# A change to a kernel

A Trainium2 kernel in Tile. Each change is traced through the code before it is run; then its result is given, and at the end why.

## The inputs

From the reference program:

~~~python
D_MODEL = 1024
BATCH = 1
SEQ = 256
DEPTH = 2
DEC_BATCH = 1
DEC_SEQ = 1024
PAST_LEN = 512
GRID_W = 64
HEAD_DIM = 64
MIX_WIDTH = D_MODEL
A_WIDTH = MIX_WIDTH // 2
A_HEADS = A_WIDTH // HEAD_DIM
B_WIDTH = MIX_WIDTH - A_WIDTH
POOL_WINDOWS = (2, 4, 8, 16)
B_GROUPS = len(POOL_WINDOWS)
B_GROUP_DIM = B_WIDTH // B_GROUPS
NA_ROWS = 8
NA_COLS = 16
NA_QCOLS = 16
NA_SPAN = NA_QCOLS + NA_COLS
C_HEADS = MIX_WIDTH // HEAD_DIM
C_KV_HEADS = 4
C_Q_WIDTH = C_HEADS * HEAD_DIM
C_KV_WIDTH = C_KV_HEADS * HEAD_DIM
C_WINDOW = 128
C_BLOCK = 128
FFN_HIDDEN = -(-8 * D_MODEL // (3 * 256)) * 256
N_AB_LAYERS = (DEPTH + 1) // 2
N_C_LAYERS = DEPTH // 2
ROPE_BASE = 10000.0
ROPE_AXIS_DIM = HEAD_DIM // 2
EPS = 1e-6
NEG_INF = -1e30
kernel_name = 'hybrid_diffusion_natten_pool_swa_step'
_drawn_inputs = setup_inputs
def setup_inputs(seed: int = 0) -> dict:
    key = jax.random.key(seed)
    ks = jax.random.split(key, 24)
    def nrm(k, shape, scale):
        return jax.random.normal(k, shape, jnp.float32) * scale
    return {
        'x_prompt': nrm(ks[0], (BATCH, SEQ, D_MODEL), 1.0),
        'x_sample': nrm(ks[1], (DEC_BATCH, DEC_SEQ, D_MODEL), 1.0),
        'cache_a_k': nrm(ks[2], (DEC_BATCH, N_AB_LAYERS, PAST_LEN, A_HEADS, HEAD_DIM), 1.0),
        'cache_a_v': nrm(ks[3], (DEC_BATCH, N_AB_LAYERS, PAST_LEN, A_HEADS, HEAD_DIM), 1.0),
        'cache_c_k': nrm(ks[4], (DEC_BATCH, N_C_LAYERS, PAST_LEN, C_KV_HEADS, HEAD_DIM), 1.0),
        'cache_c_v': nrm(ks[5], (DEC_BATCH, N_C_LAYERS, PAST_LEN, C_KV_HEADS, HEAD_DIM), 1.0),
        'c': nrm(ks[6], (DEC_BATCH, D_MODEL), 1.0),
        'c_ctx': nrm(ks[7], (D_MODEL,), 1.0),
        'w_mod': nrm(ks[8], (DEPTH, D_MODEL, 6 * D_MODEL), D_MODEL ** -0.5),
        'b_mod': nrm(ks[9], (DEPTH, 6 * D_MODEL), 0.02),
        'norm_mix': 1.0 + nrm(ks[10], (DEPTH, D_MODEL), 0.05),
        'norm_ffn': 1.0 + nrm(ks[11], (DEPTH, D_MODEL), 0.05),
        'w_in_ab': nrm(ks[12], (N_AB_LAYERS, D_MODEL, 3 * A_WIDTH + B_WIDTH), D_MODEL ** -0.5),
        'rpb_a': nrm(ks[13], (N_AB_LAYERS, A_HEADS, 2 * NA_ROWS - 1, 2 * NA_COLS - 1), 0.5),
        'w_pool': nrm(ks[14], (N_AB_LAYERS, B_GROUPS, B_GROUP_DIM, B_GROUP_DIM), B_GROUP_DIM ** -0.5),
        'pool_scale': 1.0 + nrm(ks[15], (N_AB_LAYERS, B_WIDTH), 0.05),
        'w_out_ab': nrm(ks[16], (N_AB_LAYERS, MIX_WIDTH, D_MODEL), MIX_WIDTH ** -0.5),
        'w_in_c': nrm(ks[17], (N_C_LAYERS, D_MODEL, C_Q_WIDTH + 2 * C_KV_WIDTH), D_MODEL ** -0.5),
        'sink_c': nrm(ks[18], (N_C_LAYERS, C_HEADS), 1.0),
        'w_out_c': nrm(ks[19], (N_C_LAYERS, C_Q_WIDTH, D_MODEL), C_Q_WIDTH ** -0.5),
        'w_gate_up': nrm(ks[20], (DEPTH, D_MODEL, 2 * FFN_HIDDEN), D_MODEL ** -0.5),
        'w_down': nrm(ks[21], (DEPTH, FFN_HIDDEN, D_MODEL), FFN_HIDDEN ** -0.5),
        'norm_final': 1.0 + nrm(ks[22], (D_MODEL,), 0.05),
    }
def setup_inputs(seed=0):
    import zlib
    import numpy as np
    out = dict(_drawn_inputs(seed))
    spreads = {}
    factors = {'rpb_a': 2.751, 'sink_c': 8.0}
    for name, (base, spread) in spreads.items():
        noise = np.random.default_rng([zlib.crc32(name.encode()), seed]).standard_normal(out[name].shape)
        drawn = base * np.exp(spread * noise) if base else spread * noise
        out[name] = jnp.asarray(drawn.astype(out[name].dtype))
    for name, factor in factors.items():
        out[name] = (out[name] * factor).astype(out[name].dtype)
    return out
~~~

## The kernel

This version passes the check below. Parts that the changes do not touch are left out, as marked.

~~~python
from contextlib import ExitStack
import numpy as np
import concourse.bass as bass
import concourse.tile as tile
from concourse import mybir
from concourse._compat import with_exitstack
F32 = mybir.dt.float32
F32R = mybir.dt.float32r
BF = mybir.dt.bfloat16
AF = mybir.ActivationFunctionType
OP = mybir.AluOpType
AX = mybir.AxisListType
PSUM = bass.MemoryType.PSUM
# ... lines 14 to 20 left out
HID = 2816
NHC = HID // 128
# ... lines 23 to 26 left out
SHIFT = 48
BIG = 3e38
NEG = -1e30
TB = [(0, 512), (512, 512), (1024, 256)]
# ... lines 31 to 37 left out
def mod_consts():
# ... lines 39 to 68 left out
    for g, w in enumerate(WINDOWS):
        tt = np.concatenate([np.arange(8), np.arange(PROMPT - 8, PROMPT)])
        n = np.clip(tt - w // 2 + w, 0, PROMPT) - np.clip(tt - w // 2, 0, PROMPT)
        cnt[g] = (1.0 / n).astype(np.float32).reshape(2, 8)
    return {"mask_a": mask_a.reshape(128, 6 * 384), "mask_c": mask_c, "rope": rope.reshape(128, 2 * LAT),
            "cnt": cnt.reshape(1, 64), "ident": np.eye(128, dtype=np.float32)}
def units(w):
    k, n = w.shape
    return w.reshape(k // 128, 128, n // 128, 128).transpose(2, 1, 0, 3).reshape(n // 128, 128, k)
def lay_out(x):
    f = {k: np.asarray(v) for k, v in x.items()}
    o = {}
    o["xt"] = np.concatenate([f["x_sample"][0].T, f["x_prompt"][0].T], 1).reshape(8, 128, TOK).transpose(1, 0, 2)
    o["kca"] = f["cache_a_k"][0, 0].reshape(PAST, 512).T
    o["vca"] = f["cache_a_v"][0, 0].reshape(4, 128, 512).transpose(1, 0, 2)
    o["kcc"] = f["cache_c_k"][0, 0].reshape(PAST, 256).T
    o["vcc"] = f["cache_c_v"][0, 0].reshape(4, 128, 256).transpose(1, 0, 2)
    o["cond"] = np.stack([f["c"][0], f["c_ctx"]], 0).reshape(2, 8, 128).transpose(2, 1, 0)
    o["w_mod"] = f["w_mod"].reshape(2, 8, 128, 12, 512).transpose(0, 3, 1, 2, 4)
    o["b_mod"] = f["b_mod"].reshape(2, 48, 128).transpose(2, 0, 1)
    o["norms"] = np.stack([f["norm_mix"][0], f["norm_ffn"][0], f["norm_mix"][1], f["norm_ffn"][1],
                           f["norm_final"]], 0).reshape(5, 8, 128).transpose(2, 0, 1)
    o["w_in_ab"] = units(f["w_in_ab"][0])
    o["w_out_ab"] = units(f["w_out_ab"][0])
    wc = f["w_in_c"][0]
    heads = np.array(HEADS).reshape(-1)
    o["w_in_c"] = units(np.concatenate([wc[:, :1024].reshape(D, CH, 64)[:, heads].reshape(D, 1024), wc[:, 1024:]], 1))
    o["w_out_c"] = units(f["w_out_c"][0].reshape(CH, 64, D)[heads].reshape(1024, D))
# ... lines 97 to 104 stand in the diff
    rp = np.zeros((AH, 23, 63), np.float32)
    rp[:, 4:19, 16:47] = f["rpb_a"][0]
    o["rpb"] = rp.reshape(4, 2, 23, 63).transpose(0, 2, 1, 3)
    o["sink"] = f["sink_c"][:, heads]
    o.update(mod_consts())
    return {k: np.ascontiguousarray(v) for k, v in o.items()}
@with_exitstack
def hybrid_step(ctx: ExitStack, tc: tile.TileContext, I: dict, O: list):
    nc = tc.nc
    pe, act, dve, pool, sp = nc.tensor, nc.scalar, nc.vector, nc.gpsimd, nc.sync
    ctx.enter_context(tc.manual_schedule())
    y_out, ak_out, av_out, ck_out, cv_out = O
    consts = ctx.enter_context(tc.tile_pool(name="consts", bufs=1))
    dr = ctx.enter_context(tc.tile_pool(name="dr", bufs=1, space=DRAM))
    rawp = ctx.enter_context(tc.tile_pool(name="raw", bufs=2))
    apool = ctx.enter_context(tc.tile_pool(name="apool", bufs=1))
    def open_pool(name, bufs=1, side=None, space=None):
        es = ExitStack()
        kw = dict(name=name, bufs=bufs, reuse_waits="tile")
        if side:
            kw["side"] = side
        if space is not None:
            kw["space"] = space
        p = es.enter_context(tc.tile_pool(**kw))
# ... lines 129 to 135 stand in the diff
    dve.memset(ones, 1.0)
    eps = consts.tile([128, 1], F32, name="eps")
    dve.memset(eps, EPS)
    cond_raw = consts.tile([128, 8, 2], F32, name="cond_raw")
    sp.dma_start(cond_raw, I["cond"])
# ... lines 141 to 143 left out
    act.activation(cond_raw, cond_raw, AF.Silu)
    dve.tensor_copy(cond[:, :, 0:2], cond_raw)
    bmod = consts.tile([128, 2, 48], F32, name="bmod")
    sp.dma_start(bmod, I["b_mod"])
    norms = consts.tile([128, 5, 8], F32, name="norms")
    sp.dma_start(norms, I["norms"])
    pscale = consts.tile([128, 4], F32, name="pscale")
    sinkt = consts.tile([128, CH], F32, name="sinkt")
    modv = consts.tile([128, 2, 48, 2], F32, name="modv")
    moda = consts.tile([128, 2, 2, 8, 2], F32, name="moda")
    shd = consts.tile([128, 2, 4], F32, name="shd")
    def slab(ti, j):
        p, n = apool if j == 0 or ti == 0 else bpool, TB[ti][1]
        pad = SHIFT if ti == 2 else 0
        t = p.tile([128, 8 * n + (64 if pad else 0)], F32R, name=f"A{ti}{j}")
        return t[:, pad:pad + 8 * n].rearrange("p (i c n) -> p i c n", i=2, c=4)
    class Acts:
        def __init__(self, ti):
            self.ti, self.t = ti, {}
# ... lines 163 to 168 left out
    class Background:
        def __init__(self):
            self.q = []
        def add(self, key, f, ready=0):
            self.q.append((key, ready, f))
        def space(self, key, n):
            for _ in range(n):
                self.add(key, lambda: None)
        def step(self, n=1, now=1 << 30):
            for _ in range(n):
                if not self.q or self.q[0][1] > now or self.q.pop(0)[2]():
                    return
        def need(self, key):
            while any(e[0] == key for e in self.q):
                self.q.pop(0)[2]()
        def flush(self):
            while self.q:
                self.q.pop(0)[2]()
    bg = Background()
    class Weights:
        def __init__(self, jobs, on_pool=()):
            self.on_pool, self.p, self.early, self.xraw, self.st = on_pool, None, None, None, None
            self.raws, self.units, self.hl, self.raw = [], [], {}, {}
            self.live = {"r": 0, "x": 0}
            pairs = [i for i, j in enumerate(jobs) if isinstance(j, tuple)]
            for i, j in enumerate(jobs):
                if not isinstance(j, tuple):
                    self.units.append(("u", len(self.raws)))
                    self.raws.append((j, "r"))
                elif i == pairs[0]:
                    r = []
# ... lines 200 to 206 stand in the diff
            self.load()
        def load(self):
            while self.nl < len(self.raws):
                ap, k = self.raws[self.nl]
                if self.live[k] == {"r": 2, "x": 1}[k] or (k == "x" and self.xraw is None):
                    return
                r = (rawp if k == "r" else self.xraw).tile([128, 1024], F32, name="wraw" if k == "r" else "wrawx")
                sp.dma_start(r, ap)
# ... lines 215 to 217 left out
        def free(self, r):
            self.raw.pop(r)
            self.live[self.raws[r][1]] -= 1
            self.load()
        def make(self):
# ... lines 223 to 227 left out
            if kind == "U":
                src = u
            elif kind == "A":
                src = self.st
                pool.tensor_tensor(src[:, 512:1024], u[:, 0:512], u[:, 512:1024], op=OP.add)
                pool.tensor_tensor(src[:, 0:512], g[:, 0:512], src[:, 512:1024], op=OP.subtract)
            elif kind == "B":
                pool.tensor_tensor(g[:, 0:512], g[:, 0:512], u[:, 0:512], op=OP.subtract)
                pool.tensor_tensor(g[:, 512:1024], g[:, 512:1024], self.st[:, 0:512], op=OP.add)
            if self.ns == 0 and self.early is not None:
                h = self.early.tile([128, 2, 1024], F32R, name="whl0")
            else:
                h = self.p.tile([128, 2, 1024], F32R, name="whl", bufs=4)
# ... lines 241 to 252 left out
        def take(self, n):
            i = self.pos
            self.pos += n
            self.split(i + n - 1)
            return [(j, self.hl.pop(j)) for j in range(i, i + n)]
        def done(self, i):
            self.split(i + 4)
    def dense_k(ps, w, A, ti, k):
        n = TB[ti][1]
        bg.need((ti, k))
        wh, wl = w[:, 0, 128 * k:128 * k + 128], w[:, 1, 128 * k:128 * k + 128]
        pe.matmul(ps[:, :n], wh, A[ti].part(0, k), start=(k == 0), stop=False)
        pe.matmul(ps[:, :n], wh, A[ti].part(1, k), start=False, stop=False)
        pe.matmul(ps[:, :n], wl, A[ti].part(0, k), start=False, stop=(k == 7))
    def dense(ps, w, A, ti):
        for k in range(8):
            dense_k(ps, w, A, ti, k)
    def mod_load(p, l, j, k, n, bufs):
        t = p.tile([128, n, 512], F32, name="wmod", bufs=bufs)
        sp.dma_start(t, I["w_mod"][l, j, k:k + n].rearrange("k p c -> p k c"))
        return t
    def mod_done(l, j, v):
        o = modv[:, l, 4 * j:4 * j + 4, :]
        dve.tensor_tensor(o, v, bmod[:, l, 4 * j:4 * j + 4, None].to_broadcast([128, 4, 2]), op=OP.add)
        six, half = j // 2, j % 2
        if six in (1, 4):
            k = six // 4
            g = norms[:, 2 * l + k, 4 * half:4 * half + 4, None].to_broadcast([128, 4, 2])
            dve.scalar_tensor_tensor(moda[:, l, k, 4 * half:4 * half + 4, :], o, 1.0, g, op0=OP.add, op1=OP.mult)
    def mod_now(l, j, ts):
        ps = ps_tile()
        for k in range(8):
            i = (0, 2, 1, 3)[k % 4]
            pe.matmul(ps[32 * i:32 * i + 32, :], cond[:, k, :], ts[k // 4][:, k % 4], start=(k < 4), stop=(k >= 4),
                      tile_position=(0, 32 * i))
        s = npool.tile([128, 512], F32, name="s2", bufs=3)
        act.activation(s, ps, AF.Copy)
        pt = ps_tile()
        for b in range(4):
            pe.transpose(pt[:, 128 * b:128 * b + 128], s[:, 128 * b:128 * b + 128], ident)
# ... lines 293 to 298 stand in the diff
            self.tiles = [(l, j, k) for l, j in jobs for k in range(8)]
            self.loaded, self.pos, self.nl = {}, 0, 0
            self.pending = []
            self.load(bufs)
        def load(self, upto):
# ... lines 304 to 306 left out
        def step(self):
            if self.pending:
                f = self.pending.pop(0)
                if f:
                    f()
                return True
            if self.pos >= len(self.tiles):
                return False
            l, j, k = self.tiles[self.pos]
            t = self.loaded.pop(self.pos)[:, 0]
            if k == 0:
                self.acc = [(self.sums or npool).tile([128, 512], F32, name="nacc", bufs=2) for _ in range(2)]
            for c, a in enumerate(self.acc):
                if k == 0:
                    dve.tensor_scalar(a, t, cond_raw[:, k, c:c + 1], 0.0, op0=OP.mult, op1=OP.add)
                else:
                    dve.scalar_tensor_tensor(a, t, cond_raw[:, k, c:c + 1], a, op0=OP.mult, op1=OP.add)
# ... lines 324 to 342 stand in the diff
    def mvec(l, six, k, c):
        return modv[:, l, 8 * six + k, c:c + 1]
    class Norm:
        def __init__(self, n):
            self.n = n
            self.acc = None
        def feed(self, xc, eng=pool):
            n = self.n
            if self.acc is None:
                self.acc = npool.tile([128, 512], F32, name="nacc", bufs=2)
                act.activation(self.acc[:, :n], xc, AF.Square)
            else:
                s = npool.tile([128, 512], F32, name="s2", bufs=3)
                act.activation(s[:, :n], xc, AF.Square)
                eng.tensor_tensor(self.acc[:, :n], self.acc[:, :n], s[:, :n], op=OP.add)
        def finish_a(self):
            nb = self.n // 128
            ps = ps_tile()
            for b in range(nb):
                pe.matmul(ps[:, b:b + 1], self.acc[:, 128 * b:128 * b + 128], ones[:, 0:1], start=True, stop=True)
            r = self.r = npool.tile([128, 32], F32, name="nr", bufs=2)
            act.activation(r[:, 0:nb], ps[:, 0:nb], AF.Sqrt, bias=eps, scale=1.0 / D)
            dve.reciprocal(r[:, 4:4 + nb], r[:, 0:nb])
            return True
        def finish_b(self):
            self.rstd = ps_tile()
            for b in range(self.n // 128):
                pe.transpose(self.rstd[:, 128 * b:128 * b + 128], self.r[:, 4 + b:5 + b].to_broadcast([128, 128]), ident)
    def norm_tasks(nm, x_of, l, k, ti, A, space=(0, 0)):
        n = TB[ti][1]
        c_ = COND[ti]
        t = {}
        def apply(c):
            if c < 8:
                t[c] = npool.tile([128, 512], F32, name="s2", bufs=3)
                dve.scalar_tensor_tensor(t[c][:, :n], x_of(c), moda[:, l, k, c, c_:c_ + 1], nm.rstd[:, :n],
                                         op0=OP.mult, op1=OP.mult)
                act.activation(A[ti].part(0, c), t[c][:, :n], AF.Identity, bias=mvec(l, 3 * k, c, c_))
            if c > 0:
                dve.scalar_tensor_tensor(A[ti].part(1, c - 1), t.pop(c - 1)[:, :n], mvec(l, 3 * k, c - 1, c_),
                                         A[ti].part(0, c - 1).bitcast(F32), op0=OP.add, op1=OP.subtract)
        def alloc():
            A[ti] = Acts(ti)
            return nm.finish_a()
        bg.space((ti, 0), space[0])
        bg.add((ti, 0), alloc)
        bg.space((ti, 0), space[1])
        bg.add((ti, 0), nm.finish_b)
        for c in range(9):
            bg.add((ti, max(c - 1, 0)), lambda c=c: apply(c))
    def new_x(p, ti):
        if ti < 2:
            return [p.tile([128, 512], F32, name=f"x{ti}_{c}") for c in range(8)]
        t = [p.tile([128, 4, 256], F32, name=f"x2_{i}") for i in range(2)]
        return [t[c // 4][:, c % 4, :] for c in range(8)]
    def norm_parts(nm, x, l, ti, A, g2):
        n, c_ = TB[ti][1], COND[ti]
        xc = lambda c: x[ti][c]
        def scaled(c):
            dve.scalar_tensor_tensor(xc(c), xc(c), moda[:, l, 1, c, c_:c_ + 1], nm.rstd[:, :n], op0=OP.mult, op1=OP.mult)
        def high(c):
            act.activation(A[ti].part(0, c), xc(c), AF.Identity, bias=mvec(l, 3, c, c_))
        def low(c):
            dve.scalar_tensor_tensor(A[ti].part(1, c), xc(c), mvec(l, 3, c, c_), A[ti].part(0, c).bitcast(F32),
                                     op0=OP.add, op1=OP.subtract)
        def apply(c):
            if c < 8:
                scaled(c)
                high(c)
            if c > 0:
                low(c - 1)
        def two(hi, lo, src, eng=pool):
            act.activation(hi, src, AF.Copy)
            eng.tensor_tensor(lo, src, hi.bitcast(F32), op=OP.subtract)
        def alloc():
            A[ti] = Acts(ti)
            return nm.finish_a()
        tasks = [alloc, nm.finish_b]
# ... lines 421 to 454 stand in the diff
            self.bias, self.sink = bias, sink
    class Order:
        def __init__(self, lag, **slots):
            self.lag = lag
            self.free = {k: [0] * n for k, n in slots.items()}
            self.t = {e: 0 for e in (pe, act, dve, pool)}
            self.wait, self.ready = [], []
        def add(self, prio, on, emit, after=(), take=(), give=()):
            s = {"prio": prio, "on": on, "emit": emit, "after": list(after), "take": take, "give": give, "end": None}
            self.wait.append(s)
            return s
        def run(self):
            lag = self.lag
            while self.wait or self.ready:
                for s in [s for s in self.wait if all(d["end"] is not None for d in s["after"])]:
# ... lines 470 to 472 left out
                for s in self.ready:
                    if any(len(self.free[k]) < s["take"].count(k) for k in s["take"]):
                        continue
                    own = None
                    for e, d in s["on"].items():
                        at = max([self.t[e]] + [x["end"] + (0 if e in x["on"] else lag) for x in s["after"]]
                                 + [sorted(self.free[k])[s["take"].count(k) - 1] for k in s["take"]])
                        if own is None or (at + d, at) < own[0]:
                            own = ((at + d, at), at, e, d)
                    _, at, e, d = own
                    if best is None or (at, s["prio"]) < best[0]:
                        best = ((at, s["prio"]), s, e, d)
                (at, _), s, e, d = best
# ... lines 486 to 495 left out
    def attention(p, us, NP, NT, NR, NB, lag, early, spare, bias_ns, lead):
        psS, c1 = attn_psum
        NU = len(us)
        S, P, M, T, B, PO = {}, {}, {}, {}, {}, {}
        def scores(a):
            bg.need(a)
            for u in (a, a + 1):
                S[u] = psS.tile([128, 1024], F32, name="ps_s", bufs=2)
# ... lines 504 to 545 left out
        def transposes(u, lo, hi):
            nb = us[u].nb
            if lo == 0:
                T[u] = (p.tile([128, 896], F32, name="sT", bufs=NT) if nb == 1 else
# ... lines 550 to 574 left out
        def in_turn(on, emit, after, take=(), give=()):
# ... lines 576 to 606 left out
        def combine(a):
            b, nb, nj = a + 1, us[a].nb, us[a].n // 128 // us[a].nb
            cuts = [0, 4, nj] if nj > 4 else [0, nj]
            for j0, j1 in zip(cuts, cuts[1:]):
                last = j1 == nj
# ... lines 612 to 625 left out
    def hi_lo(hi, lo, src):
        act.activation(hi, src, AF.Copy)
        dve.tensor_tensor(lo, src, hi.bitcast(F32), op=OP.subtract)
    def split_out(p, dst, src, scale=1.0):
        n = dst.shape[-1]
        t = p.tile([128, 2, 512], F32R, name="stg", bufs=4 if p is st_pool else 3)
        hi, lo = t[:, 0, 0:n], t[:, 1, 0:n]
        act.activation(hi, src, AF.Copy, scale=scale)
        if isinstance(scale, float) and scale == 1.0:
            dve.tensor_tensor(lo, src, hi.bitcast(F32), op=OP.subtract)
        else:
            dve.scalar_tensor_tensor(lo, src, scale, hi.bitcast(F32), op0=OP.mult, op1=OP.subtract)
        sp.dma_start(dst, t[:, :, 0:n].bitcast(F32))
    class Slots:
        def __init__(self, shape, names):
            self.shape, self.names, self.pools, self.i = shape, names, {}, 0
# ... lines 642 to 644 left out
        def tile(self):
            n = self.names[self.i % len(self.names)]
            self.i += 1
            return self.pools[n].tile(self.shape, F32R, name=n, bufs=1)
    def parts_in(slots, src):
        t = slots.tile()
        sp.dma_start(t.bitcast(F32), src)
# ... lines 652 to 658 stand in the diff
    def out_proj(W, x, l, A, md, xr, ready):
        nms = [Norm(n) for _, n in TB]
        A2 = [None] * 3
        dve.tensor_tensor(shd[:, l, :, None], modv[:, l, 28:32, 0:1], modv[:, l, 24:28, 0:1], op=OP.subtract)
        g2 = None
        for g in range(2):
            ws = W.take(4)
            for ti, (o, n) in enumerate(TB):
                for j, (wi, w) in enumerate(ws):
                    u = 4 * g + j
                    pt = ps_tile()
                    dense(pt, w, A, ti)
                    xc = x[ti][u]
# ... lines 672 to 685 stand in the diff
                    t = norm_parts(nms[ti], x, l, ti, A2, g2)
                    if ti < 2:
# ... lines 688 to 698 stand in the diff
        hd = [[dr.tile([128, 2, c, n], F32, name=f"hd{l}_{q}_{ti}") for ti, (_, n) in enumerate(TB)]
              for q, c in enumerate(GROUPS)]
        half = lambda t: lambda i, c: t[:, i, c]
# ... lines 702 to 711 stand in the diff
            for c in range(4):
                wh, wl = w[:, 0, off + 128 * c:off + 128 * c + 128], w[:, 1, off + 128 * c:off + 128 * c + 128]
                pe.matmul(pt, wh, t(0, c), start=(c == 0), stop=False)
# ... lines 715 to 724 stand in the diff
            sp.dma_start(t[:, :, 0:n, :].bitcast(F32), hd[q][ti])
            H[q, ti] = t
        def load_x(ti):
            x[ti] = new_x(xp, ti)
            for c in range(8):
                sp.dma_start(x[ti][c], xr[ti][:, c, :])
        def front(i, s):
            now[0] = i
            s["G"] = W.take(1)[0]
            w = s["G"][1]
            bg.need((0, 7))
# ... lines 736 to 749 stand in the diff
            dense(pg, w, A, 2)
# ... lines 751 to 764 stand in the diff
            mstep()
            m = prod(w, 512, "T1")
            z = npool.tile([128, 512], F32, name="s2", bufs=3)
# ... lines 768 to 774 stand in the diff
            pool.tensor_tensor(a, a, z, op=OP.add)
            pool.tensor_tensor(z, v, z, op=OP.add)
            mstep()
            if last:
# ... lines 779 to 822 stand in the diff
            for k in range(nk):
                wh, wl = w[:, 0, off + 128 * k:off + 128 * k + 128], w[:, 1, off + 128 * k:off + 128 * k + 128]
                pe.matmul(pt[:, :n], wh, t[:, 0, k], start=(k == 0), stop=False)
                pe.matmul(pt[:, :n], wh, t[:, 1, k], start=False, stop=False)
                pe.matmul(pt[:, :n], wl, t[:, 0, k], start=False, stop=(k == nk - 1))
            xc = x[ti][m]
            dve.scalar_tensor_tensor(xc, pt[:, :n], mvec(l, 5, m, COND[ti]), xc, op0=OP.mult, op1=OP.add)
            if nm is not None:
                nm.feed(xc)
            elif ti == 0:
# ... lines 833 to 844 stand in the diff
                load_h(0, 0)
                load_h(0, 1)
            prompt_gate(i, S[i])
            back(i, S[i])
        load_x(0)
        load_x(2)
        for ti in range(3):
            load_h(1, ti)
        for q in range(NQ):
            down(q)
            if q == NQ - 2 and md is not None:
                md.all()
            if q + 2 < NQ:
                for ti in range(3):
                    load_h(q + 2, ti)
    def psum_dense(name):
        ps, close = open_pool(name, space=PSUM)
        return lambda: ps.tile([128, 512], F32, name="psd", bufs=8), close
    ps_tile, close_ps = psum_dense("ps0")
# ... lines 864 to 867 left out
    npool, close_np = open_pool("np0")
    xin = [nx.tile([128, 8, n], F32, name=f"xin{ti}") for ti, (_, n) in enumerate(TB)]
    wp, close_wp = open_pool("w0")
    m0, close_m0 = open_pool("m0")
    for c in range(0, 8, 2):
        sp.dma_start(xin[0][:, c:c + 2, :], I["xt"][:, c:c + 2, 0:512])
    wm = {2: [mod_load(m0, 0, 2, k, 4, 4) for k in (0, 4)]}
    W = Weights([I["w_in_ab"][col[k] + i] for k, i in order0])
    W.p = wp
    wm[0] = [mod_load(m0, 0, 0, k, 4, 4) for k in (0, 4)]
    x0 = Norm(512)
# ... lines 879 to 884 left out
    A = [Acts(0), None, None]
    def apply0(c):
        t = npool.tile([128, 512], F32, name="s2", bufs=3)
# ... lines 888 to 890 left out
        dve.tensor_tensor(A[0].part(1, c), t, A[0].part(0, c).bitcast(F32), op=OP.subtract)
# ... lines 892 to 896 left out
    for ti in (1, 2):
# ... lines 898 to 903 left out
        for pt, (_, w) in zip(pts, ws0):
            dense_k(pt, w, A, 0, c)
    ws0 += W.take(2)
    for pt, (_, w) in list(zip(pts, ws0))[2:]:
# ... lines 908 to 913 left out
        for pt, (_, w) in zip(pts, ws0):
# ... lines 915 to 922 left out
    md = Mod(st_pool, [(0, j) for j in range(4, 10)], 4)
    for ti in (1, 2):
        nm = Norm(TB[ti][1])
        for c in range(8):
            bg.add((ti, 0), lambda c=c, nm=nm, ti=ti: nm.feed(xin[ti][:, c, :], dve))
        norm_tasks(nm, lambda c, ti=ti: xin[ti][:, c, :], 0, 0, ti, A)
# ... lines 929 to 955 left out
                t = npool.tile([128, 512], F32, name="s2", bufs=3)
# ... lines 957 to 971 left out
        t = npool.tile([128, PAST], F32, name="s2", bufs=3)
# ... lines 973 to 996 left out
        pt = ps_tile()
# ... lines 998 to 1003 left out
        gt = prep[hp]["G"] = (p if hp % 2 else ra).tile([128, 16, 2, 48], F32, name="G", bufs=1)
# ... lines 1005 to 1015 left out
    for gi, size in enumerate((4, 2, 2, 2, 2, 2, 2)):
        grp = order0[pos:pos + size]
        pos += size
        ws = ws0 if gi == 0 else W.take(size)
        for ti in range(3):
# ... lines 1021 to 1084 left out
    W = Weights([I["w_out_ab"][u] for u in range(8)] + ff_jobs(0) + [I["w_in_c"][col[k] + i] for k, i in order1],
                (118, 119, 120, 121))
    A = [Acts(ti) for ti in range(3)]
# ... lines 1088 to 1102 left out
        n, bufs, label = {"c": (4, 2, "Vc"), "p": (2, 2, "Vp")}.get(name, (4, 3, "V"))
# ... lines 1104 to 1124 left out
    def first_weights():
        close_ra()
        xpool, nxt["x"] = open_pool("x0", side="right")
        xt = nxt["xt"] = [new_x(xpool, ti) for ti in range(3)]
# ... lines 1129 to 1188 left out
    xt, close_x = nxt["xt"], nxt["x"]
    ps_tile, close_ps = psum_dense("ps1")
    bpool, close_b = open_pool("ab1")
    npool, close_np = open_pool("np1")
    wp, close_wp = open_pool("w1")
    W.p = wp
    mix_b(1)
    mix_b(2)
    mp, close_m = open_pool("md", side="right")
    md = Mod(mp, [(0, 10), (0, 11)], 3, mp)
    def gu_pool(W, xp, closes):
        def ready():
            for f in closes:
# ... lines 1202 to 1207 stand in the diff
        return ready
# ... lines 1209 to 1221 stand in the diff
    p, close_p = open_pool("in1")
    rope = p.tile([128, 2, LAT], F32, name="rope")
    sp.dma_start(rope, I["rope"].rearrange("p (a b) -> p a b", a=2))
    qd1 = [dr.tile([128, 2, TOK], F32, name=f"qe{i}") for i in range(8)]
    kd1 = [dr.tile([128, 2, KTOK], F32, name=f"ke{i}") for i in range(2)]
    vd1 = [dr.tile([128, 10, 128], F32, name=f"ve{i}") for i in range(2)]
    def v_out1(i, ti, t):
        o, n = TB[ti]
        m = n // 128
        pt = ps_tile()
        for j in range(m):
            pe.transpose(pt[:, 128 * j:128 * j + 128], t[:, 128 * j:128 * j + 128], ident)
        v = p.tile([128, 4, 128], F32, name="vst", bufs=1)
        act.activation(v[:, 0:m, :].rearrange("p a b -> p (a b)"), pt[:, 0:n], AF.Copy)
        sp.dma_start(vd1[i][:, o // 128:o // 128 + m, :], v[:, 0:m, :])
    def in_out1(kind, i, pt, ti):
# ... lines 1238 to 1244 left out
        act.activation(t[:, :n], pt[:, :n], AF.Copy, scale=sc)
        if ti == 2:
            sp.dma_start((ck_out if kind == "k" else cv_out)[128 * i:128 * i + 128, :], t[:, :n])
# ... lines 1248 to 1250 left out
        if ti < 2:
            r = npool.tile([128, 512], F32, name="s2", bufs=3)
# ... lines 1253 to 1270 left out
    for gi, size in enumerate((4, 2, 2, 2, 2)):
        grp = order1[pos:pos + size]
        pos += size
        ws = W.take(size)
        for ti in range(3):
# ... lines 1276 to 1305 left out
    W = Weights([I["w_out_c"][u] for u in range(8)] + ff_jobs(1))
    A = [Acts(ti) for ti in range(3)]
# ... lines 1308 to 1316 left out
    for c in range(8):
        j, key = c // 4, 18 * c
        st = prep1[j]
# ... lines 1320 to 1356 left out
    ps_tile, close_ps = psum_dense("ps2")
    npool, close_np = open_pool("np2")
    wp, close_wp = open_pool("w2")
    W.p = wp
    xpool, close_x = open_pool("x1", side="right")
    xt = [new_x(xpool, ti) for ti in range(3)]
    for k in range(8):
        for ti in range(3):
            sp.dma_start(xt[ti][k], xs[ti][:, k, :])
    xr = [dr.tile([128, 8, n], F32, name=f"xr1_{ti}") for ti, (_, n) in enumerate(TB)]
    A, g2 = out_proj(W, xt, 1, A, None, xr, gu_pool(W, xpool, []))
    def tail1(ti, nm):
        o, n = TB[ti]
        def f(c):
            x = xt[ti][c]
            dve.scalar_tensor_tensor(x, x, norms[:, 4, c:c + 1], nm.rstd[:, :n], op0=OP.mult, op1=OP.mult)
            sp.dma_start(y_out[:, c, o:o + n], x)
# ... lines 1374 to 1391 left out
def kernel(**inputs):
# ... lines 1393 to 1398 left out
    arrays, I, O = {}, {}, []
    for name, a in laid.items():
        arrays[f"in_{name}_dram"] = a
        I[name] = nc.dram_tensor(f"in_{name}_dram", a.shape, _mybir.dt.from_np(a.dtype), kind="ExternalInput").ap()
# ... lines 1403 to 1412 left out
~~~

## The check

Each version is built for the chip and then run in the instruction-level simulator with its race detector on. The run must end, and the outputs must be finite and agree with the reference within bounds. A version can fail by a data race, a semaphore race, a deadlock, NaN or inf, wrong values, a read of memory that it has not written, or a refusal by the build. The simulator fills memory that was never written with NaN and refuses most reads of bytes that still belong to an earlier tile. Tile gives a tile its slot at its first write; tiles of one tag take their slots in the order in which the code first writes them, while other ready work may be reordered; a deadlock over slots is found when the kernel is built.

## Change 1, to the kernel above

~~~diff
--- before.py
+++ after.py
@@ -97,8 +97,8 @@
     o["w_gu"] = np.stack([units(f["w_gate_up"][l]) for l in range(2)], 0)
     wd = f["w_down"].reshape(2, NHC, 128, 8, 128).transpose(0, 2, 3, 1, 4)
     o["w_down"] = np.stack([np.concatenate(
-        [wd[l, :, m:m + 2, 4 * q:4 * q + 4].reshape(128, 1024) for q in range(5) for m in range(0, 8, 2)]
-        + [wd[l, :, m:m + 4, 20:22].reshape(128, 1024) for m in (0, 4)], 0).reshape(NHC, 128, 1024)
+        [wd[l, :, m:m + 4, 0:2].reshape(128, 1024) for m in (0, 4)]
+        + [wd[l, :, m:m + 2, q:q + 4].reshape(128, 1024) for q in range(2, NHC, 4) for m in range(0, 8, 2)], 0).reshape(NHC, 128, 1024)
         for l in range(2)], 0)
     o["w_pool"] = f["w_pool"][0].transpose(1, 0, 2)
     o["pool_scale"] = f["pool_scale"][0].reshape(4, 128).T
@@ -129,7 +129,8 @@
         p_close = es.close
         return p, p_close
     padr = ctx.enter_context(tc.tile_pool(name="padr", bufs=1, side="right"))
-    padr.tile([128, 24], F32, name="pad")
+    padr.tile([128, 16], F32, name="pad")
+    consts.tile([128, 8], F32, name="padl")
     ident = consts.tile([128, 128], F32, name="ident")
     sp.dma_start(ident, I["ident"])
     ones = consts.tile([128, 64], F32, name="ones")
@@ -200,7 +201,8 @@
                     for k, ap in enumerate(a for m in pairs for a in jobs[m]):
                         r.append(len(self.raws))
                         self.raws.append((ap, "x" if k % 3 == 2 else "r"))
-                    first = [("G", 0), ("G", 1), ("A", 0), ("B", 0), ("U", 0), ("A", 1), ("B", 1), ("U", 1)]
+                    first = [(k, m) for k in ("G", "AB", "U") for m in range(2)]
+                    first = [(c, m) for k, m in first for c in k]
                     for k, m in first + [(k, m) for m in range(2, len(pairs)) for k in "GABU"]:
                         self.units.append((k, r[2 * m]))
             self.nl = self.ns = self.pos = 0
@@ -293,6 +295,12 @@
         v = npool.tile([128, 32], F32, name="mv", bufs=2)[:, 0:8].rearrange("p (b x) -> p b x", x=2)
         dve.tensor_reduce(v, pt.rearrange("p (b i x) -> p b x i", b=4, i=4)[:, :, 0:2, :], axis=AX.X, op=OP.add)
         mod_done(l, j, v)
+    class Halves:
+        def __init__(self, t):
+            self.t, self.i = t, 0
+        def tile(self, *_, **__):
+            self.i ^= 1
+            return self.t[:, 512 * self.i:512 * self.i + 512].rearrange("p (a n) -> p a n", a=1)
     class Mod:
         def __init__(self, p, jobs, bufs, sums=None):
             self.p, self.bufs, self.sums = p, bufs, sums
@@ -324,19 +332,15 @@
             self.pos += 1
             self.load(self.pos + self.bufs)
             if k == 7:
-                self.pending = [lambda: self.sum(self.acc), lambda: self.finish(l, j)]
+                acc, v = self.acc, npool.tile([128, 32], F32, name="mv", bufs=2)[:, 0:8].rearrange("p (b x) -> p b x", x=2)
+                self.pending = [None, None, lambda: self.sum(acc[0], v, 0), lambda: self.sum(acc[1], v, 1),
+                                lambda: mod_done(l, j, v)]
             return True
-        def sum(self, acc):
-            ps = ps_tile()
-            for c in range(2):
-                pe.matmul(ps[64 * c:64 * c + 64, :], ones, acc[c], start=True, stop=True, tile_position=(0, 64 * c))
-            self.s = acc[0]
-            act.activation(self.s, ps, AF.Copy)
-        def finish(self, l, j):
+        def sum(self, acc, v, c):
             pt = ps_tile()
             for b in range(4):
-                pe.transpose(pt[:, 128 * b:128 * b + 128], self.s[:, 128 * b:128 * b + 128], ident)
-            mod_done(l, j, pt.rearrange("p (b c i) -> p b c i", b=4, c=2)[:, :, :, 0])
+                pe.transpose(pt[:, 128 * b:128 * b + 128], acc[:, 128 * b:128 * b + 128], ident)
+            dve.tensor_reduce(v[:, :, c], pt.rearrange("p (b i) -> p b i", b=4), axis=AX.X, op=OP.add)
         def all(self):
             while self.step():
                 pass
@@ -421,34 +425,34 @@
         if ti != 1:
             tasks += [lambda c=c: apply(c) for c in range(9)]
             return [((ti, max(i - 3, 0)), 0, f) for i, f in enumerate(tasks)]
-        t1, (xp, ts, t3, t4) = {}, g2[1:]
+        xp, ts, t3, t4 = g2[1:]
+        def temp(in0, scalar, in1, op0, op1):
+            t = npool.tile([128, 512], F32, name="s2", bufs=3)
+            dve.scalar_tensor_tensor(t, in0, scalar, in1, op0=op0, op1=op1)
+            return t
         def instead(b, c):
             return [xp.tile([128, 512], F32R, name=f"x{b}_{k}") for k in (c, c + 4)]
+        def q22(c):
+            scaled(c + 4)
+            high(c + 4)
+            low(c + 4)
         def first(c):
+            scaled(c)
             dve.tensor_tensor(x[0][c], xc(c), x[0][c], op=OP.subtract)
             two(A[1].half(0)[:, 0, c], A[1].half(0)[:, 1, c], x[0][c])
         def second(c):
-            t = t1[c] = npool.tile([128, 512], F32, name="s2", bufs=3)
-            dve.scalar_tensor_tensor(t, x[0][c], mvec(l, 3, c + 4, 0), xc(c + 4), op0=OP.subtract, op1=OP.subtract)
-            two(ts[:, 0, c], ts[:, 1, c], t)
+            dve.scalar_tensor_tensor(x[0][c], x[0][c], mvec(l, 3, c + 4, 0), xc(c + 4), op0=OP.subtract, op1=OP.subtract)
+            two(ts[:, 0, c], ts[:, 1, c], x[0][c], pool if c % 2 else dve)
         def third(c):
-            t, u = t1.pop(c), npool.tile([128, 512], F32, name="s2", bufs=3)
-            dve.scalar_tensor_tensor(u, x[0][c + 4], mvec(l, 3, c + 4, 0), t, op0=OP.add, op1=OP.add)
+            t = temp(xc(c + 4), shd[:, l, c:c + 1], xc(c), OP.add, OP.subtract)
+            t3[c] = instead(1, c)
+            two(*t3[c], t)
+        def fourth(c):
+            t = temp(x[0][c + 4], mvec(l, 3, c + 4, 0), x[0][c], OP.add, OP.add)
             t4[c] = instead(0, c)
-            two(*t4[c], u)
-        def fourth(c):
-            high(c + 4)
-            low(c + 4)
-            u = npool.tile([128, 512], F32, name="s2", bufs=3)
-            dve.scalar_tensor_tensor(u, xc(c + 4), shd[:, l, c:c + 1], xc(c), op0=OP.add, op1=OP.subtract)
-            t3[c] = instead(1, c)
-            two(*t3[c], u)
-        def pair(c):
-            scaled(c)
-            scaled(c + 4)
-        tasks += [lambda c=c: pair(c) for c in range(4)]
-        tasks += [lambda c=c, f=f: f(c) for c in range(4) for f in (first, second, third, fourth)]
-        return [("T", 0, f) for f in tasks]
+            two(*t4[c], t, pool if c % 2 else dve)
+        return [("Q22", 0, f) for f in tasks] + [(k, 0, lambda c=c, f=f: f(c)) for k, f in (
+            ("Q22", q22), ("T1", first), ("T2", second), ("T3", third), ("T4", fourth)) for c in range(4)]
     class Unit:
         def __init__(self, n, segs, vs, out, nb=1, bias=None, sink=None):
             self.n, self.segs, self.vs, self.out, self.nb = n, segs, vs, out, nb
@@ -652,7 +656,7 @@
         return t
     def part(t, h, a, n):
         return lambda i: t[64 * h:64 * h + 64, i, a:a + n]
-    GROUPS = [4, 4, 4, 4, 4, 2]
+    GROUPS = [2, 4, 4, 4, 4, 4]
     def ff_jobs(l):
         gu = I["w_gu"][l]
         return [(gu[i], gu[NHC + i]) for i in range(NHC)] + [I["w_down"][l, i] for i in range(NHC)]
@@ -672,14 +676,14 @@
                     dve.scalar_tensor_tensor(xc, pt[:, :n], mvec(l, 2, u, COND[ti]), xc, op0=OP.mult, op1=OP.add)
                     if g == 1:
                         nms[ti].feed(x[ti][j])
-                        nms[ti].feed(xc)
+                        nms[ti].feed(xc, dve if j == 3 else pool)
                     sp.dma_start(xr[ti][:, u, :], xc)
-                    if ti == 2 and (g == 0 or j < 2):
+                    if ti == 2:
                         W.done(wi)
                     if md is not None and g == 0:
                         md.step()
                         md.step()
-                    bg.step(3)
+                    bg.step((5, 5, 4 if j else 1)[ti])
                 if g == 1:
                     if ti == 0:
                         g2 = ready()
@@ -688,11 +692,11 @@
                         bg.q += t
                     else:
                         q = bg.q
-                        bg.q = t[:1] + q[:3] + t[1:2] + q[3:5]
-                        q, t = q[5:], t[2:]
+                        bg.q = t[:1] + q[:1] + t[1:2] + q[1:2]
+                        q, t = q[2:], t[2:]
                         while q or t:
-                            bg.q += t[:1] + q[:1]
-                            q, t = q[1:], t[1:]
+                            bg.q += t[:2] + q[:1]
+                            q, t = q[1:], t[2:]
         return A2, g2
     def ffn(W, l, x, A, g2, tail, md, xr):
         gq, xp, t2, t3, t4 = g2
@@ -702,10 +706,9 @@
         quad = {"Q11": half(A[0].half(0)), "Q21": half(A[0].half(1)), "Q22": half(A[1].half(1)), "T1": half(A[1].half(0)),
                 "T2": half(t2), "T3": lambda i, c: t3[c][i], "T4": lambda i, c: t4[c][i]}
         H, now = {}, [0]
-        def mstep(n=1):
-            for _ in range(n):
-                if md is not None and now[0] > 1:
-                    md.step()
+        def mstep():
+            if md is not None and now[0] > 1:
+                md.step()
         def prod(w, off, name):
             pt = ps_tile()
             t = quad[name]
@@ -715,10 +718,12 @@
                 pe.matmul(pt, wh, t(1, c), start=False, stop=False)
                 pe.matmul(pt, wl, t(0, c), start=False, stop=(c == 3))
             return pt
+        def place(i, ti):
+            return hd[(i + 2) // 4][ti][:, :, i if i < 2 else (i + 2) % 4, :]
         def spill(i, ti, src):
             h = xp.tile([128, 2, 512], F32R, name="x2_1")
             hi_lo(h[:, 0], h[:, 1], src)
-            sp.dma_start(hd[i // 4][ti][:, :, i % 4, :], h.bitcast(F32))
+            sp.dma_start(place(i, ti), h.bitcast(F32))
         def load_h(q, ti):
             t = slab(ti, q % 2) if ti == 2 else slab(q % 2, ti)
             n = GROUPS[q]
@@ -736,14 +741,13 @@
             m = prod(w, 0, "Q11")
             a = s["a"] = gq.tile([128, 512], F32, name="ea", bufs=2)
             act.activation(a, m, AF.Copy)
-            bg.step(5)
+            bg.step(6 if i else 2)
             mstep()
             m = prod(w, 512, "Q21")
             c = s["c"] = gq.tile([128, 512], F32, name="ec", bufs=2)
             dve.tensor_tensor(c, a, m, op=OP.add)
             act.activation(c, c, AF.Silu)
-            bg.step(5)
-            mstep()
+            bg.step(6)
         def prompt_gate(i, s):
             wi, w = s["G"]
             pg = ps_tile()
@@ -751,14 +755,62 @@
             sg = s["sg"] = (npool.tile([128, 512], F32, name="nacc", bufs=2) if i < 2 else
                             npool.tile([128, 512], F32, name="s2", bufs=3))
             act.activation(sg[:, 0:256], pg[:, 0:256], AF.Silu)
-            if i == 0:
-                W.st = xp.tile([128, 1024], F32, name="x2_0")
             W.done(wi)
-            bg.step(5)
+            bg.step(2)
+        def up_prompt(i, s, w):
+            pu, sg = ps_tile(), s["sg"]
+            dense(pu, w, A, 2)
+            dve.tensor_tensor(sg[:, 0:256], sg[:, 0:256], pu[:, 0:256], op=OP.mult)
+            h = gq.tile([128, 2, 256], F32R, name="ph", bufs=1)
+            hi_lo(h[:, 0], h[:, 1], sg[:, 0:256])
+            sp.dma_start(place(i, 2), h.bitcast(F32))
+        def c21(i, s, w, v):
+            m = prod(w, 512, "T4")
+            dve.tensor_tensor(v, v, m, op=OP.add)
+            dve.tensor_tensor(s["c"], s["c"], v, op=OP.mult)
+            spill(i, 0, s["c"])
+        def c12(i, a, z):
+            act.activation(a, a, AF.Silu)
+            dve.tensor_tensor(a, a, z, op=OP.mult)
+            spill(i, 1, a)
+        def begin():
+            for i in range(2):
+                front(i, S[i])
+            for i in range(2):
+                prompt_gate(i, S[i])
+            ws = W.take(4)
+            wa, wb = ws[0::2], ws[1::2]
+            W.st = xp.tile([128, 1024], F32, name="x2_0")
+            bg.need("Q22")
+            m3 = [prod(wb[i][1], 512, "Q22") for i in range(2)]
+            bg.need("T1")
+            m5 = [prod(wa[i][1], 512, "T1") for i in range(2)]
+            bg.need("T2")
+            for i in range(2):
+                m = prod(wa[i][1], 0, "T2")
+                dve.tensor_tensor(S[i]["a"], S[i]["a"], m, op=OP.add)
+                if i == 0:
+                    W.done(wa[0][0])
+            bg.need("T4")
+            for i in range(2):
+                a = S[i]["a"]
+                m = prod(wb[i][1], 0, "T3")
+                v, z = (npool.tile([128, 512], F32, name="s2", bufs=3) for _ in range(2))
+                dve.tensor_tensor(v, a, m, op=OP.add)
+                W.done(wb[i][0])
+                if i == 0:
+                    W.done(wa[1][0])
+                dve.tensor_tensor(a, a, m5[i], op=OP.add)
+                dve.tensor_tensor(z, v, m5[i], op=OP.add)
+                dve.tensor_tensor(a, a, m3[i], op=OP.add)
+                c12(i, a, z)
+                wi, w = W.take(1)[0]
+                up_prompt(i, S[i], w)
+                c21(i, S[i], w, v)
+                W.done(wi)
         def back(i, s):
             last = i == NHC - 1
-            bg.need("T")
-            a, c, sg = s["a"], s["c"], s["sg"]
+            a, c = s["a"], s["c"]
             wi, w = W.take(1)[0]
             m = prod(w, 0, "T2")
             dve.tensor_tensor(a, a, m, op=OP.add)
@@ -768,7 +820,10 @@
             act.activation(z, m, AF.Copy)
             W.done(wi)
             mstep()
-            wi, w = W.take(1)[0]
+            (wi, w), (ui, uw) = W.take(2 if last else 1) + ([] if last else [(None, None)])
+            if last:
+                up_prompt(i, s, uw)
+                load_h(0, 2)
             m = prod(w, 0, "T3")
             v = npool.tile([128, 512], F32, name="s2", bufs=3)
             dve.tensor_tensor(v, a, m, op=OP.add)
@@ -779,44 +834,34 @@
                 load_x(1)
             m = prod(w, 512, "Q22")
             dve.tensor_tensor(a, a, m, op=OP.add)
-            act.activation(a, a, AF.Silu)
-            dve.tensor_tensor(a, a, z, op=OP.mult)
-            spill(i, 1, a)
+            c12(i, a, z)
             W.done(wi)
             mstep()
-            wi, w = W.take(1)[0]
-            pu = ps_tile()
-            dense(pu, w, A, 2)
-            dve.tensor_tensor(sg[:, 0:256], sg[:, 0:256], pu[:, 0:256], op=OP.mult)
-            h = gq.tile([128, 2, 256], F32R, name="ph", bufs=1)
-            hi_lo(h[:, 0], h[:, 1], sg[:, 0:256])
-            sp.dma_start(hd[i // 4][2][:, :, i % 4, :], h.bitcast(F32))
-            if last:
-                load_h(0, 2)
-            m = prod(w, 512, "T4")
-            dve.tensor_tensor(v, v, m, op=OP.add)
-            dve.tensor_tensor(c, c, v, op=OP.mult)
-            spill(i, 0, c)
-            W.done(wi)
+            if not last:
+                ui, uw = W.take(1)[0]
+                up_prompt(i, s, uw)
+            c21(i, s, uw, v)
+            W.done(ui)
             mstep()
         def down(q):
+            n = 8 // GROUPS[q]
             if q < NQ - 1:
-                for mp in range(4):
+                for m in range(0, 8, n):
                     wi, w = W.take(1)[0]
-                    for m in (2 * mp, 2 * mp + 1):
+                    for k in range(n):
                         for ti in range(3):
-                            mix(q, m, ti, w, 512 * (m % 2), None)
+                            mix(q, m + k, ti, w, 128 * GROUPS[q] * k, None)
                     W.done(wi)
                 return
-            ws = W.take(2)
+            ws = W.take(4)
             for ti in range(3):
                 nm = Norm(TB[ti][1])
                 for m in range(8):
-                    mix(q, m, ti, ws[m // 4][1], 256 * (m % 4), nm)
-                    bg.step(1)
+                    mix(q, m, ti, ws[m // 2][1], 512 * (m % 2), nm)
+                    bg.step(2)
+                    if ti == 2 and m % 2:
+                        W.done(ws[m // 2][0])
                 tail(ti, nm)
-            for wi, _ in ws:
-                W.done(wi)
         def mix(q, m, ti, w, off, nm):
             n, t, nk = TB[ti][1], H[q, ti], GROUPS[q]
             pt = ps_tile()
@@ -833,12 +878,9 @@
                 mstep()
         NQ = len(GROUPS)
         S = [{} for _ in range(NHC)]
-        front(0, S[0])
-        front(1, S[1])
-        prompt_gate(0, S[0])
-        prompt_gate(1, S[1])
-        back(0, S[0])
-        back(1, S[1])
+        begin()
+        if md is not None:
+            md = Mod(Halves(wp.tile([128, 1024], F32, name="st")), md, 2)
         for i in range(2, NHC):
             front(i, S[i])
             if i == NHC - 1:
@@ -1202,6 +1244,7 @@
                 f()
             gq, close = open_pool("gq", side="right")
             W.xraw = gq
+            W.st = wp.tile([128, 1024], F32, name="st")
             W.load()
             closers.append(close)
             return gq, xp, gq.tile([128, 2, 4, 512], F32R, name="T2"), {}, {}
@@ -1209,13 +1252,13 @@
     closers = []
     xr = [dr.tile([128, 8, n], F32, name=f"xr0_{ti}") for ti, (_, n) in enumerate(TB)]
     A, g2 = out_proj(W, xt, 0, A, md, xr, gu_pool(W, nxt["xp"], [md.all, close_m, nxt["w"]]))
-    md = Mod(wp, [(1, j) for j in range(12)], 2)
+    md = [(1, j) for j in range(12)]
     xs = [dr.tile([128, 8, n], F32, name=f"xs_{ti}") for ti, (_, n) in enumerate(TB)]
     A1 = [None] * 3
     def tail0(ti, nm):
         for c in range(8):
             sp.dma_start(xs[ti][:, c, :], xt[ti][c])
-        norm_tasks(nm, lambda c: xt[ti][c], 1, 0, ti, A1, ((8, 1), (6, 1), (0, 1))[ti])
+        norm_tasks(nm, lambda c: xt[ti][c], 1, 0, ti, A1, (1, 1))
     ffn(W, 0, xt, A, g2, tail0, md, xr)
     closers.pop()()
     A = A1
~~~

### Trace

1. The hunks, in order.
- `w_down` layout: the group of two hidden chunks goes first.
- `pad` becomes 16 floats on the right plus `padl` of 8 in `consts`.
- Unit order of the first two pairs becomes G0 G1 A0 B0 A1 B1 U0 U1.
- `Halves` is new; `Mod` sums by transposes and `tensor_reduce` into tag `mv`.
- `norm_parts` for `ti == 1` gets new tasks, in-place `x[0]`, and keys Q22, T1 to T4.
- `GROUPS` and `place` change.
- `out_proj` changes its `done` and `step` calls and its interleave.
- `begin` replaces the first two `back` calls; `c12`, `c21` and `up_prompt` are split out.
- `back`, `down`, `st` in `wp`, and the `tail0` spacing change.

2. Does the new layout agree with `down`? `wd[l]` is [128, 8, 22, 128]. The first two raws hold four outputs by two chunks, 256 columns per output. `GROUPS[0] = 2` gives `n = 4` and offset `128 * 2 * k`, which is 256k. Later raws hold two outputs by four chunks, with `n = 2` and offset 512k. The last group takes four and uses `ws[m // 2]`, `512 * (m % 2)`. The count is 2 + 5·4 = 22 = NHC. `place`: i=0,1 go to `hd[0]` index i; i=2 to `hd[1]` index 0; i=21 to `hd[5]` index 3. All agree.

3. Pads: 96 bytes become 64 + 32, with no net growth. `mv` adds 2·128 bytes to pools that lacked it, and `st` adds 4 KiB to `wp`; in layer 0 `wmod` (2 × 2 KiB) used to stand in `wp`. The full totals depend on lines left out.

4. Can the first pairs be made with two `wraw` and one `wrawx`? Raws are G0 r, U0 r, G1 x, U1 r. A0 and B0 use G0 and U0, then G0 goes and U1 loads beside U0. A1 and B1 use G1 (x) and U1. U0 is intact, since A and B write only `st` and `g`. A1 overwrites `st` after B0 read it, in pool order with Tile's tracking. The freeing lines are left out; the limits {2, 1} are enough if G goes after B.

5. Is `W.st` set before A0? Units 0–7 are `w_out`, G0=8, G1=9, A0=10, B0=11, A1=12, B1=13, U0=14, U1=15. `ready()` runs at `g == 1, ti == 0` and sets `W.st`. `W.done(6)` at `ti == 2` makes unit 10. In `begin`, `done(8)` makes 12 and `done(9)` makes 13, both before `W.st` moves to `x2_0`. The next A is unit 17, on `x2_0`, whose old `x[2]` readers ended by `prompt_gate`'s `dense`, which needs every (2, k). That question is settled.

6. Do the four `whl` slots jam in `begin`? Trip i=0: `done(10)` makes 14, `done(11)` 15, `done(12)` 16; U0=14 is taken, and `done(14)` makes 17 and 18 while 13 is still unread by T3 of i=1. Unit 17 can have 14's slot; unit 18 must wait for 13's. Its scalar and vector writes then hold those queues until the PE runs `prod(wb[1][1], 0, "T3")`. That product needs `t3`, unit 13 and a PSUM slot. Live PSUM tiles are `m3[1]` and `m5[1]`; the others were read by vector instructions emitted earlier than the split. So the PE proceeds without the held queues, and no cycle forms. `done(13)` and `done(15)` follow, and 19 uses 15's slot.

7. Are the new activations the same algebra? `first` makes x0 = x1 − x0, where the shift cancels. `second` subtracts shift and x1[c+4] in place. `third` is x1[c+4] + shd − x1[c]; `fourth` is x0[c+4] + shift + x0[c]. These are the old values, with `third` and `fourth` exchanged along with their names. `scaled(c+4)` runs in `q22` and `scaled(c)` in `first`, both before use. `instead(1, c)` takes the slots of x1[c] and x1[c+4] after `temp` emitted their last read; `instead(0, c)` likewise.

8. Does any product precede its operand? `need("Q22")`, `need("T1")`, `need("T2")` stand before their products, and `need("T4")` also drains T3. PTL order for block 0: four `step(5)` calls during `ti == 1` cover its eleven tasks, so `x[0]` is fully scaled and split before `first` overwrites it. PSUM peak in `begin` is m3 2 + m5 2 plus transients, under 8.

9. `begin` arithmetic: a += T2; v = a + T3; a += m5; z = v + m5; a += m3; silu; times z; v += T4. It matches `back`. Each vector instruction has at most one PSUM input, as the Trainium skill's PSUM page requires. `s2` holds v and z of one trip plus one; z(0) ends in `c12(0)` before z(1). `sg` uses `nacc`, free before `md` steps.

10. `Mod`: `pt[q, 128b + p] = acc[p, 128b + q]`; the reduction over the last axis gives [128, 4] into `v[:, :, c]`, and `mod_done` wants [128, 4, 2]. Pending entries finish before the next job's accumulators are taken. In layer 0's `out_proj`, 26 steps are needed and 24 given; `md.all` in the closes does the rest.

11. `Halves`: are halves overwritten early? Tiles 0 and 1 go to halves 1 and 0; after step 0, tile 2 is loaded into half 1, emitted after its readers, so Tile orders the DMA after them. `md` is a list until after `begin`, but `mstep` needs `now[0] > 1`, so nothing calls `.step` on it. The second `st` waits only for B1's read and the tile's other accesses by the A and B units and the split of A, all already emitted.

12. In `back`, the last trip takes B and U; `load_h(0, 2)` follows the last `dense` on A[2]. `hd[0]` is complete since trip 1. The final `down` releases a weight after the odd m of `ti == 2`, its last reader. With spacing (1, 1), `Acts(0)` takes A00 and A01, last read by group 4; group 5 stands in A10, A11 and A21, so `Acts(1)` comes after `tail(1)`. No overlap.

13. The riskiest access is unit 18's write into 13's slot, closed by `prod(wb[1][1], 0, "T3")` being independent of the held queues. What remains open is space and the hidden stepping of the first `Mod`, on which the printed lines show no fault. The forecast is a pass.

Verdict before the run: it passes the check (chance of passing: 70 in 100).

### Result

The version passed the check.

## Why change 1 passed

A near version deadlocked:

~~~text
DeadlockException: Deadlock detected!
Tile whl_11033 (needed by I-11034, InstActivation from kernel.py::243) is waiting for a slot of tag 'whl' (without tag= or offset=, a tile's tag is its name) of pool 'w1' (bufs=4); all of that tag's slots are held by whl_10721, whl_10761, whl_10858, whl_10885.
Tile x2_0_10909 (needed by I-10911, InstDMACopy from kernel.py::735) is waiting for a slot of tag 'x2_0' (without tag= or offset=, a tile's tag is its name) of pool 'x0' (bufs=1); all of that tag's slots are held by x2_0_6636.
[cut]
~~~

From that version to this one:

~~~diff
--- before.py
+++ after.py
@@ -781,4 +781,5 @@
             ws = W.take(4)
             wa, wb = ws[0::2], ws[1::2]
+            W.st = xp.tile([128, 1024], F32, name="x2_0")
             bg.need("Q22")
             m3 = [prod(wb[i][1], 512, "Q22") for i in range(2)]
@@ -880,5 +881,5 @@
         begin()
         if md is not None:
-            md = Mod(Halves(xp.tile([128, 1024], F32, name="x2_0")), md, 2)
+            md = Mod(Halves(wp.tile([128, 1024], F32, name="st")), md, 2)
         for i in range(2, NHC):
             front(i, S[i])
~~~

The place most easily broken is the tag `x2_0` of pool `x0`, which has one slot. `load_x(2)` needs that slot for the new `x[2]` before the first `down`.

The passing version puts `W.st` there. The tile's accesses are those of the A and B units, on the pool engine and in the split of A, whose source is `self.st`, and the last pair is made before `back` of the last trip uses it. All accesses are therefore emitted before `load_x(2)`, and the slot comes free. The modulation halves stand in tag `st` of `wp`, whose first tile has its last read in B1 during `begin`.

The near version had it the other way round: `Mod(Halves(xp.tile([128, 1024], F32, name="x2_0")), md, 2)`. `Mod` lives on into `down`, up to `md.all()` at `q == NQ - 2`, and its loads are issued with `sp.dma_start`, on the queue that `load_x(2)` also uses. The message says `x2_0_10909` waits for the slot held by `x2_0_6636`, likely the `Halves` tile. Its release needs later `Mod` loads and steps, which stand behind the waiting DMA. The `whl` line is likely a consequence.

The rule comes from the code and the message: a slot is freed only after all accesses of its tile. Tile found the cycle while building, so nothing reached a chip.

The trace in hindsight. The forecast was right, but the deciding point was only half reached. Step 5 followed the old `x[2]` readers out of `x2_0`, and step 11 found that the second `st` "waits only for B1's read and the tile's other accesses by the A and B units and the split of A". Neither asked whether the `x2_0` tile is released before `load_x(2)`. Step 13 named unit 18's `whl` slot as the riskiest, while the near version's wait over `x2_0` explains its deadlock without it. The pass settles the open doubts about space and the hidden stepping of the first `Mod`, for the simulator. Steps 3, 4 and 12 rested partly on left-out lines: the pool totals, when a raw is freed, and where `Acts` places its slabs.

To carry over. When a change moves a long-lived staging buffer into a one-slot tag, check that its last access is emitted before the next tile of that tag is first written, and which DMA queue both use.
